# A change to a kernel

A Trainium2 kernel in raw Bass. Each change is traced through the code before it is run; then its result is given, and at the end why.

## The inputs

From the reference program:

~~~python
D_MODEL = 1024
BATCH = 1
SEQ = 256
DEPTH = 2
HEAD_DIM = 64
HEADS_PER_GROUP = 4
GROUP_WIDTH = HEADS_PER_GROUP * HEAD_DIM
N_MIXERS = 4
D_MIX = N_MIXERS * GROUP_WIDTH
MLA_Q_RANK = 192
MLA_KV_RANK = 128
MLA_NOPE_DIM = HEAD_DIM
MLA_ROPE_DIM = 32
MLA_V_DIM = HEAD_DIM
ROPE_THETA = 10000.0
Q_BLOCK = 128
MOBA_BLOCK = 256
MOBA_TOPK = 3
MOBA_Q_CHUNK = 32
CONV_WIDTH = 31
NUM_BUCKETS = 32
MAX_DISTANCE = 1024
NORM_EPS = 1e-6
COLS_MLA = MLA_Q_RANK + MLA_KV_RANK + MLA_ROPE_DIM
COLS_SB = 3 * GROUP_WIDTH
COLS_MOBA = 3 * GROUP_WIDTH
COLS_CONV = 2 * GROUP_WIDTH
COLS_GATE = D_MIX
D_IN_PROJ = COLS_MLA + COLS_SB + COLS_MOBA + COLS_CONV + COLS_GATE
SPLITS = [COLS_MLA, COLS_MLA + COLS_SB, COLS_MLA + COLS_SB + COLS_MOBA,
          COLS_MLA + COLS_SB + COLS_MOBA + COLS_CONV]
CHUNK = 64
N_MIXERS_2 = 2
GLA_HEADS = 4
GLA_DK = D_MODEL // 2
GLA_DV = D_MODEL
GLA_DK_HEAD = GLA_DK // GLA_HEADS
GLA_DV_HEAD = GLA_DV // GLA_HEADS
GLA_GATE_RANK = 16
MAX_REL = 128
def setup_inputs(seed=0):
    out = dict(first_inputs(seed))
    for name, value in second_inputs(seed + 1).items():
        if name != "x":
            out[name + "_2"] = value
    return out
def setup_inputs(seed=0):
    import zlib
    import numpy as np
    out = dict(_drawn_inputs(seed))
    spreads = {}
    factors = {'mla_q_norm_g': 5.222,
     'mla_kv_norm_g': 2.984,
     'conv_ln_b': 3.386,
     'gla_b_gk_2': 7.111,
     'gla_g_norm_2': 23.59,
     'att_b_in_2': 7.52,
     'att_rel_bias_2': 5.903}
    for name, (base, spread) in spreads.items():
        noise = np.random.default_rng([zlib.crc32(name.encode()), seed]).standard_normal(out[name].shape)
        drawn = base * np.exp(spread * noise) if base else spread * noise
        out[name] = __import__('jax').numpy.asarray(drawn.astype(out[name].dtype))
    for name, factor in factors.items():
        out[name] = (out[name] * factor).astype(out[name].dtype)
    return out
~~~

## The kernel

This version passes the check below. Parts that the changes do not touch are left out, as marked.

~~~python
from contextlib import ExitStack
import math
import concourse.bass as bass
from concourse import mybir
import numpy as np
F32 = mybir.dt.float32
U32 = mybir.dt.uint32
I32 = mybir.dt.int32
ALU = mybir.AluOpType
ACT = mybir.ActivationFunctionType
P = 128
S = 256
NT = S // P
D = 1024
KC = D // P
DEPTH = 2
EPS = 1e-6
ROOT_GUESS = 0x5F3759DF
H = 4
# ... lines 20 to 29 left out
UNIT = 2048
SLOTS = 6
# ... lines 32 to 39 left out
(U_MLA0, U_MLA1, U_CA, U_CG, U_BQ, U_BK, U_V0, U_V1, U_CQ, U_CK, U_G0, U_G1, U_G2, U_G3,
 U_O0, U_O1, U_O2, U_O3) = W_AT
# ... lines 42 to 52 left out
ALPHA = (2.0 * DEPTH) ** 0.25
LN_EPS = 1e-5
ATT_H = 16
GROUPS = 16
B_ADA, B_LNG, B_LNB, B_GN, B_QK = 0, 64, 88, 112, 120
NCOLB = 136
ARENA = 21104
AG = 9
NG = 16 + AG
N_GLA = DEPTH * U1
N_FF0 = N_GLA + NG
# ... lines 64 to 74 stand in the diff
        self.sem, self.per = sem, per
    def at(self, layer, k):
        return layer * self.per + k if self.per else k
class Chain:
    def __init__(self, eng, sem):
        self.eng, self.sem, self.n = eng, sem, 0
    def do(self, ins):
        ins.then_inc(self.sem, 1)
        self.n += 1
    def pass_waits(self):
        self.eng.sem_inc(self.sem, 1)
        self.n += 1
    def sync(self, back=0):
        self.eng.wait_ge(self.sem, self.n - back)
def build(nc, x, units, cols, small, post_g, consts, onehot, rel_bias, ccol, crow_in, colb_in, ada_rows,
          ln_rows, low_in, gk_in, att_line, v_row, out):
    with ExitStack() as ctx:
# ... lines 92 to 97 left out
        psum = ctx.enter_context(nc.psum_tensor("bank", [P, 8 * 512], F32))
        bank = [psum[:, 512 * i:512 * (i + 1)] for i in range(8)]
        G, A = bank[:4], bank[4:]
# ... lines 101 to 106 left out
        raw = sb("raw", [P, SLOTS, UNIT])
        xt = sb("xt", [P, NT, D])
# ... lines 109 to 111 left out
        yT = sb("yT", [P, KC, S])
        ada = sb("ada", [P, 2 * D])
        acc = sb("acc", [P, DEPTH, 4 * KC])
# ... lines 115 to 143 left out
        bst = sb("bst", [P, NT, 12])
        bag = sb("bag", [P, NT, 2])
        eps, eps_x = sb("eps", [P, 1]), sb("eps_x", [P, 1])
        pre = sb("pre", [P, DEPTH, KC])
        ssx, ssy, ybias, yneg = sb("ssx", [P, NT]), sb("ssy", [P, 2 * NT]), sb("ybias", [P, NT]), sb("yneg", [P, NT])
        root, neg, inv, err, rst = (sb(n, [P, NT]) for n in ("root", "neg", "inv", "err", "rst"))
# ... lines 150 to 193 left out
        at = views()
        at(NCOL + NSMALL + D + H * S)
        mu_cn, ct_qn = at(NT * MLA_IN + NT * (QR + KVR)), at(3 * S + NT * H * QD)
        OUT_W = DEPTH * [[[lbeta[:, 0:D], nl[:, 0:D], flat3(qT), flat3(kT)],
                 [flat4(qkB), flat4(qkC), mu_cn[:, 0:D], ct_qn[:, 0:D]]]]
        OUT_D = DEPTH * [[[b.rearrange("p (k n) -> p k n", k=2) for b in (
# ... lines 200 to 202 left out
        OUT_S = [ct_qn[:, D:D + 512], flat4(kn)[:, 0:512], flat3(th), flat4(va)]
        view2 = views()
        gate_row = view2(3, D)
# ... lines 206 to 208 left out
        ytmp = view2(NT, D)
# ... lines 210 to 212 left out
        state = view3(3, H, S)
        la, las = (state[:, i].rearrange("p h s -> p (h s)").rearrange("p (t d) -> p t d", t=NT) for i in range(2))
        cum = state[:, 2]
        epos, eneg, eend = view3(H, S), view3(H, S), view3(H, S)
        qf, qb, kf, kb, ke = (view3(H, S) for _ in range(5))
        ken = view3(NT, H, P)
        vg = yT.rearrange("p k s -> p (k s)").rearrange("p (t d) -> p t d", t=NT)
        att = view3(H, NT, P)
# ... lines 221 to 236 left out
        used = [sem(f"used{i}") for i in range(SLOTS)]
# ... lines 238 to 277 left out
        y_ready = event("y_ready", 5)
        conv_ready = event("conv_ready", 2)
        cvp_ready = event("cvp_ready", 3)
# ... lines 281 to 288 left out
        modc_used, coef_ready, gate_used = event("modc_used", 2), event("coef_ready", 2), event("gate_used", 2)
        tp_ready = event("tp_ready", 4)
        y_part, eps_ready = sem("y_part"), sem("eps_ready")
        var_ready, root_ready = event("var_ready", NT), event("root_ready", NT)
# ... lines 293 to 299 left out
        og_psum, og_sq, og_ready, ogp_ready, yg_ready = (sem(n) for n in (
            "og_psum", "og_sq", "og_ready", "ogp_ready", "yg_ready"))
# ... lines 302 to 306 left out
        GATE_ROW = {(0, 0): 0, (0, 1): 1, (1, 0): 0, (1, 1): 2}
        wsum = yT[:].rearrange("p a b -> p (a b)").rearrange("p (i n) -> p i n", i=4)
        wsum_last = gateT[:].rearrange("p a b -> p (a b)").rearrange("p (i n) -> p i n", i=4)
        usum = [b[:].rearrange("p a b -> p (a b)").rearrange("p (i k n) -> p i k n", i=4, k=4) for b in (ytmp, gateT)]
        SB = G + A[1:4]
        OUT_PARTS = ((0, slice(0, D)), (1, slice(0, 512)), (1, slice(512, D)))
# ... lines 313 to 315 left out
        asum = [b.rearrange("p (i k n) -> p i k n", i=4, k=4) for b in (
            arena[:, stay:stay + UNIT], gateT[:].rearrange("p a b -> p (a b)"), ytmp[:].rearrange("p a b -> p (a b)"))]
# ... lines 318 to 322 left out
        MIX_SUMS = [four(flat((ytmp, gateT)[u % 2])) for u in range(7)]
        MIX_SUMS.append(four(state[:, 0:2].rearrange("p i h s -> p (i h s)")))
        MIX_BANKS = ((G[2], G[3]), (A[2], A[3]), (G[2], G[3]), (A[2], A[3]), (A[0], A[1]), (A[2], A[3]),
                     (G[0], G[1]), (G[2], G[3]))
        MIX_OUT = [[ke[:, 2 * u + c].rearrange("p (t n) -> p t n", t=NT) for c in range(2)] for u in range(2)]
        MIX_OUT += [[vg[:, :, S * u + c * P:S * u + (c + 1) * P] for c in range(2)] for u in range(4)]
        MIX_OUT += [[gateT[:, 2 * u + c].rearrange("p (t n) -> p t n", t=NT) for c in range(2)] for u in range(2)]
        mix_tmp = [b[:, 0:384].rearrange("p (i n) -> p i n", i=3) for b in (
            ken.rearrange("p t h d -> p (t h d)"), cum.rearrange("p h s -> p (h s)"))]
        msum_ready, mtsum_ready, mix_drained = (sem(n) for n in ("msum_ready", "mtsum_ready", "mix_drained"))
        w_gated, sum_ready, dev_ready = (sem(n) for n in ("w_gated", "sum_ready", "dev_ready"))
        sx, nmean = sb("sx", [P, 2 * NT]), sb("nmean", [P, NT])
# ... lines 335 to 341 stand in the diff
            eng.wait_ge(landed[n % SLOTS], 16 * (turns + n // SLOTS + 1))
        def wait_used(eng, turns, n):
            eng.wait_ge(used[n % SLOTS], turns + n // SLOTS + 1)
        N_UNITS = units.shape[0]
        block = ctx.enter_context(nc.Block())
        @block.sync
        def _(sp):
            sp.dma_start(cact[:], ccol).then_inc(ccol_in, 16)
            sp.dma_start(xt[:, 0, :], x[0, 0:P, :]).then_inc(x_in[0], 16)
            sp.dma_start(ident, consts[:, K_ID:K_ID + P]).then_inc(ident_in, 16)
            sp.dma_start(xt[:, 1, :], x[0, P:S, :]).then_inc(x_in[1], 16)
            for s in range(SLOTS):
                sp.dma_start(raw[:, s, :], units[s, :, :]).then_inc(landed[s], 16)
# ... lines 355 to 358 left out
            with sp.Fori(1, N_UNITS // SLOTS) as i:
                for s in range(SLOTS):
                    sp.wait_ge(used[s], i)
                    sp.dma_start(raw[:, s, :], units[i * SLOTS + s, :, :]).then_inc(landed[s], 16)
            for i, (t, c) in enumerate(OUT_PARTS):
                sp.wait_ge(xu_ready.sem, xu_ready.at(3, i + 1))
                sp.dma_start(out[0, t * P:(t + 1) * P, c], xt[:, t, c]).then_inc(y_out, 16)
            sp.wait_ge(y_out, 16 * len(OUT_PARTS))
        @block.gpsimd
        def _(pool):
            ch = Chain(pool, pool_step)
            pool.memset(zeros[:], 0.0).then_inc(zeros_ready, 1)
            pool.memset(eps[:], LN_EPS).then_inc(eps_ready, 1)
            pool.memset(eps_x[:], EPS).then_inc(eps_ready, 1)
            pool.memset(relb[:], 1.0).then_inc(ones_ready, 1)
            for l in range(DEPTH):
# ... lines 375 to 397 left out
            for l in range(1, DEPTH):
                layer_vectors(l)
            pool.wait_ge(x_new.sem, 2 * DEPTH + 2)
            pool.dma_start(gate_row[:].rearrange("p r d -> p (r d)"), ada_rows[:, 0:3 * D].to_broadcast([P, 3 * D])).then_inc(row_in, 16)
            pool.dma_start(ln_row[:].rearrange("p g d -> p (g d)"), ln_rows[0, :, :].to_broadcast([P, 2 * D])).then_inc(lnrow_in, 16)
            pool.memset(low[0:32, :], 1.0).then_inc(low_ones, 1)
            pool.memset(att[:], 0.0).then_inc(att_zero, 1)
# ... lines 405 to 409 left out
            pool.dma_start(gate_row[:, 0, :], ada_rows[:, 3 * D:].to_broadcast([P, D])).then_inc(row_in, 16)
            pool.dma_start(vrow[:], v_row.to_broadcast([P, D])).then_inc(line2_in, 16)
            def quad_weights(u):
                n = N_ATT + 3 + u
                w = raw[:, n % SLOTS, :].rearrange("p (k n) -> p k n", k=KC)
# ... lines 415 to 420 left out
                ch.do(pool.tensor_tensor(d[:, 2], a[0][0], a[1][0], ALU.subtract))
                ch.sync(1)
                ch.do(pool.tensor_tensor(d[:, 1], d[:, 0], a[0][0], ALU.subtract))
                ch.sync()
                pool.tensor_tensor(d[:, 3], a[0][1], d[:, 1], ALU.subtract).then_inc(asum_ready, 1)
# ... lines 426 to 457 left out
            pool.wait_ge(gate_used.sem, 4)
            n = N_FF1 + 2 * GROUPS - 1
            wait_landed(pool, 0, n)
            for c in range(2):
                w = raw[:, n % SLOTS, c * D:(c + 1) * D]
                pool.tensor_tensor(w, w, gate_row[:, GATE_ROW[1, 1], :], ALU.mult).then_inc(w_gated, 1)
        @block.scalar
        def _(act):
# ... lines 466 to 483 left out
            def x_square(l, t):
                act.wait_ge(x_new.sem, x_new.at(l, t + 1))
                ch.do(act.activation(nl[:, 0:D], xt[:, t, :], ACT.Square, accum_out=ssx[:, t:t + 1]))
# ... lines 487 to 507 left out
            def root_of(s, t):
                act.wait_ge(var_ready.sem, var_ready.at(s, t + 1))
                act.activation(root[:, t:t + 1], bag[:, t, 1:2], ACT.Sqrt, bias=eps[:]).then_inc(root_ready.sem, 1)
# ... lines 511 to 521 left out
            act.wait_ge(pre_in, 16 * DEPTH)
            layer_input(0, 0)
            for l in range(DEPTH):
# ... lines 525 to 650 left out
            act.activation(epos[:], cum[:], ACT.Exp).then_inc(decay_ready, 1)
            act.activation(eneg[:], cum[:], ACT.Exp, scale=-1.0).then_inc(decay_ready, 1)
# ... lines 653 to 658 left out
            for t in range(NT):
                act.activation(ken[:, t].rearrange("p h d -> p (h d)"), G[2 + t][:], ACT.Copy).then_inc(ken_ready, 1)
            def gates(g0):
                for g in (g0, g0 + 1):
# ... lines 663 to 666 left out
                    else:
                        wait_used(act, 0, N_GLA + GW_AT[8 + g])
# ... lines 669 to 671 left out
            for g in range(2):
                act.activation(state[:, 0, 2 * g:2 * g + 2, :], G[g][:], ACT.Copy).then_inc(st0_ready, 1)
# ... lines 674 to 722 left out
        def _(dve):
# ... lines 724 to 738 left out
            def row_unit(n, before, i, dst):
                wait_landed(dve, 0, n)
                for c in range(2):
# ... lines 742 to 752 left out
                    else:
                        ins.then_inc(used[n % SLOTS], 1)
            def column_unit(n, dst):
                wait_landed(dve, 0, n)
                ch.pass_waits()
                for c in range(2):
# ... lines 759 to 763 left out
                    else:
                        ins.then_inc(used[n % SLOTS], 1)
# ... lines 766 to 799 left out
            def head_max(h0, j, banks, bias, scale, again=False):
# ... lines 801 to 804 left out
                ch.pass_waits()
# ... lines 806 to 821 left out
            def coefficients(s):
                lay, i = s // 2, s % 2
                c = slice(16 * i, 16 * (i + 1))
                wait_used(dve, 0, (A_AT[A1 - 1], U1 + A_AT[A1 - 1], ADA_1[19], ADA_1[19])[s])
# ... lines 826 to 850 left out
            def x_scale(l, t):
# ... lines 852 to 854 left out
                dve.tensor_scalar(xs[:, t, :], xt[:, t, :], rst[:, t:t + 1], None, ALU.mult).then_inc(xs_ready.sem, 1)
# ... lines 856 to 871 left out
            def out_weights(l, half, part):
                u, w = OUT_UNITS[l][2 * half:2 * half + 2], OUT_W[l][half]
                b = [[raw[:, u[h] % SLOTS, k * D:(k + 1) * D] for h in range(2)] for k in range(2)]
                if part == 0:
                    ch.do(dve.tensor_tensor(w[0], b[0][1], b[0][0], ALU.subtract))
                    ch.sync()
                    dve.tensor_tensor(w[1], b[1][1], w[0], ALU.subtract).then_inc(ow_ready.sem, 2)
                elif part == 1:
                    dve.wait_ge(ow_ready.sem, ow_ready.at(l, 4 * half + 2))
                    dve.tensor_tensor(w[3], w[1], b[1][0], ALU.subtract).then_inc(ow_ready.sem, 1)
                else:
                    dve.tensor_tensor(w[2], b[1][1], b[0][1], ALU.subtract).then_inc(ow_ready.sem, 1)
            def out_inputs(l, half):
                d = OUT_D[l][half]
                a = [[yT[:, 4 * half + 2 * k:4 * half + 2 * k + 2, t * P:(t + 1) * P] for k in range(2)] for t in range(NT)]
                ch.do(dve.tensor_tensor(d[0], a[1][0], a[1][1], ALU.add))
                ch.do(dve.tensor_tensor(d[2], a[0][0], a[1][0], ALU.subtract))
                ch.sync(1)
                ch.do(dve.tensor_tensor(d[1], d[0], a[0][0], ALU.subtract))
                ch.sync()
                dve.tensor_tensor(d[3], a[0][1], d[1], ALU.subtract).then_inc(oi_ready.sem, 1)
            def out_sum(l, k, dst, a, b):
                dve.wait_ge(op_ready.sem, op_ready.at(l, k))
                if b is None:
                    ch.do(dve.tensor_copy(dst, a))
                else:
                    ch.do(dve.tensor_tensor(dst, a, b, ALU.add))
                ch.sync()
            def out_told(l, k, i, a, b, op=ALU.add):
                dve.wait_ge(op_ready.sem, op_ready.at(l, k))
# ... lines 902 to 906 left out
            dve.wait_ge(pre_in, 16 * DEPTH)
            for l in range(DEPTH):
# ... lines 909 to 1004 left out
                for j in range(2 * H):
# ... lines 1006 to 1028 left out
                    if j == 1:
# ... lines 1030 to 1033 left out
                        ch.pass_waits()
# ... lines 1035 to 1037 left out
                        dve.tensor_scalar(ms[:, 0:2], bag[:, :, 1], EPS, None, ALU.add).then_inc(ms_ready.sem, 1)
                    if j == 3:
                        inv_root(2 * l + 2, 2)
                        for t in range(NT):
                            dve.tensor_scalar(cnat[:, t, :], G[2][:, t * GW:(t + 1) * GW], bag[:, t, 0:1],
                                              rs[:, t:t + 1], ALU.subtract, ALU.mult).then_inc(cnat_ready.sem, 1)
# ... lines 1044 to 1060 left out
                s0, s1, s2, s3 = OUT_S
# ... lines 1062 to 1082 left out
            def gate_rows(lay):
                dve.wait_ge(row_in, 16 * (lay + 1))
                for r, (g, h, b) in enumerate(zip((0, 0, 1, 1), (0, 1, 0, 1), ROWB[lay])):
                    dve.wait_ge(modr_psum.sem, modr_psum.at(lay, 1 + r // 3))
                    row = gate_row[:, GATE_ROW[lay, g], h * 512:(h + 1) * 512]
                    ins = dve.scalar_tensor_tensor(row, b[:], 1.0, row, ALU.add, ALU.add)
                    if r % 2:
                        ins.then_inc(gate_used.sem, 1)
                    else:
                        ch.do(ins)
            def ada_unit_1(n, idx):
                part, i = idx // 4, idx % 4
                if part in (2, 5):
                    row_unit(n, ADA_1[idx - 1], i, ada[:, part // 3 * D:(part // 3 + 1) * D])
                else:
                    m = (0, 1, 3, 4).index(part)
                    column_unit(n, acc[:, 1, m * KC + 2 * i:m * KC + 2 * i + 2])
# ... lines 1100 to 1109 left out
            def residual(s, t):
# ... lines 1111 to 1121 left out
                ch.pass_waits()
                dve.bn_aggr(bag[:, t, :], bst[:, t, :]).then_inc(var_ready.sem, 1)
                dve.wait_ge(var_ready.sem, var_ready.at(s, t + 1))
# ... lines 1125 to 1134 left out
            def normed(s, t):
                inv_root_of(s, t)
                dve.tensor_scalar(xs[:, t, :], xt[:, t, :], bag[:, t, 0:1], rst[:, t:t + 1], ALU.subtract,
                                  ALU.mult).then_inc(xn_ready.sem, 1)
            def boundary(s, y_waits):
                dve.wait_ge(gate_used.sem, gate_used.at(s // 2, s % 2 + 1))
                if s == 2:
                    dve.wait_ge(xu_ready.sem, xu_ready.at(s - 1, 1))
                for h in range(2):
                    gated(s, 0, h, y_waits[h])
                residual(s, 0)
                if s % 2:
                    gated(s, 1, 0, y_waits[2])
                normed(s, 0)
                for h in range(s % 2, 2):
                    gated(s, 1, h, y_waits[2 + h])
                residual(s, 1)
                normed(s, 1)
            def last_boundary(y_waits):
                def residual_sum(t):
                    for h in range(2):
                        c = slice(h * 512, (h + 1) * 512)
                        y_waits[2 * t + h]()
                        ch.pass_waits()
                        ch.do(dve.tensor_tensor_reduce(out=xt[:, t, c], in0=G[2 * h + t][:], in1=xt[:, t, c], scale=1.0,
# ... lines 1160 to 1165 left out
                def scaled(t):
                    for u, c in OUT_PARTS:
                        if u == t:
                            ch.do(dve.scalar_tensor_tensor(xs[:, t, c], xt[:, t, c], nmean[:, t:t + 1], ln_row[:, 0, c],
                                                           ALU.add, ALU.mult))
                def finished(t):
                    o = slice(t, t + 1)
                    dve.wait_ge(dev_ready, t + 1)
                    ch.do(dve.tensor_scalar(neg[:, o], ssx[:, o], -0.5 / D, -0.5 * LN_EPS, ALU.mult, ALU.add))
                    inv_root_of(3, t)
                    for u, c in OUT_PARTS:
                        if u == t:
                            dve.scalar_tensor_tensor(xt[:, t, c], xs[:, t, c], rst[:, o], ln_row[:, 1, c], ALU.mult,
# ... lines 1179 to 1186 left out
            def y_told(s, n):
                return [lambda k=k: dve.wait_ge(y_part, Y_BASE[s] + k + 1) for k in range(n)]
            def y_used(*units):
                return [lambda n=n: wait_used(dve, 0, n) for n in units]
            def x_piece(s, i):
# ... lines 1192 to 1195 left out
                if i < 2:
                    ch.do(dve.tensor_tensor(xt[:, t, :], xs[:, t, :], ln_row[:, 0, :], ALU.mult))
                else:
                    if t == 0:
                        ch.sync()
                    ins = dve.tensor_tensor(xt[:, t, :], xt[:, t, :], ln_row[:, 1, :], ALU.add)
# ... lines 1202 to 1211 left out
            def token_sums(s, tsum, told):
# ... lines 1213 to 1215 left out
                ch.do(dve.tensor_tensor(tsum[:, 0], b[0][1], b[0][0], ALU.subtract))
                ch.do(dve.tensor_tensor(tsum[:, 2], b[1][1], b[0][1], ALU.subtract))
                ch.sync(1)
                ch.do(dve.tensor_tensor(tsum[:, 1], b[1][1], tsum[:, 0], ALU.subtract))
                ch.sync()
                dve.tensor_tensor(tsum[:, 3], b[1][0], tsum[:, 1], ALU.subtract).then_inc(told, 1)
            def up_sums(n, g):
                w = raw[:, n % SLOTS, :].rearrange("p (k n) -> p k n", k=KC)
# ... lines 1224 to 1227 left out
                ch.do(dve.tensor_tensor(u[:, 2], a[0][0], a[1][0], ALU.subtract))
                ch.sync(1)
                ch.do(dve.tensor_tensor(u[:, 1], u[:, 0], a[0][0], ALU.subtract))
                ch.sync()
                dve.tensor_tensor(u[:, 3], a[0][1], u[:, 1], ALU.subtract).then_inc(usum_ready.sem, 1)
# ... lines 1233 to 1248 left out
            def hidden_sums(s, g, k):
# ... lines 1250 to 1252 left out
                ch.do(dve.tensor_tensor(hsum[:, k, 2], a[0][0], a[1][0], ALU.subtract))
                ch.sync(1)
                ch.do(dve.tensor_tensor(hsum[:, k, 1], hsum[:, k, 0], a[0][0], ALU.subtract))
                ch.sync()
                dve.tensor_tensor(hsum[:, k, 3], a[0][1], hsum[:, k, 1], ALU.subtract).then_inc(hsum_ready.sem, 1)
            def weight_sums(n, w=wsum):
                b = [[raw[:, n % SLOTS, c * D + h * 512:c * D + (h + 1) * 512] for h in range(2)] for c in range(2)]
                wait_landed(dve, 0, n)
                ch.do(dve.tensor_tensor(w[:, 0], b[0][1], b[0][0], ALU.subtract))
                ch.do(dve.tensor_tensor(w[:, 2], b[1][1], b[0][1], ALU.subtract))
                ch.sync(1)
                ch.do(dve.tensor_tensor(w[:, 1], b[1][1], w[:, 0], ALU.subtract))
                ch.sync()
                dve.tensor_tensor(w[:, 3], w[:, 1], b[1][0], ALU.subtract).then_inc(wsum_ready.sem, 1)
            def seven_sums(last):
                p = [b[:] for b in SB]
                c = [[ytmp[:, t, h * 512:(h + 1) * 512] for h in range(2)] for t in range(NT)]
# ... lines 1270 to 1280 left out
                ch.do(dve.tensor_tensor(c[1][0], c[1][0], p[3], ALU.subtract))
                ch.sync(2)
                dve.tensor_tensor(c[0][1], c[0][1], p[2], ALU.add).then_inc(seven_ready.sem, 1)
            def half_residual(s, h):
                lay, g = s // 2, s % 2
                c = slice(h * 512, (h + 1) * 512)
                dve.wait_ge(seven_ready.sem, seven_ready.at(lay, 1))
                for t in range(NT):
                    ch.do(dve.tensor_tensor(ytmp[:, t, c], ytmp[:, t, c], gate_row[:, GATE_ROW[lay, g], c], ALU.mult))
                for t in range(NT):
                    ch.sync(1)
                    ch.do(dve.scalar_tensor_tensor(xt[:, t, c], xt[:, t, c], ALPHA, ytmp[:, t, c], ALU.mult, ALU.add))
                ch.sync()
            def groups(s, n0, per):
# ... lines 1295 to 1298 left out
                for g in range(SEVEN - 1):
# ... lines 1300 to 1310 left out
                    if per == 9:
                        ada_unit_1(ADA_1[AG + g], AG + g)
                if per == 9:
                    ada_unit_1(ADA_1[AG + SEVEN - 1], AG + SEVEN - 1)
                    coefficients(2)
                    coefficients(3)
                dve.wait_ge(gate_used.sem, gate_used.at(lay, 2))
# ... lines 1318 to 1324 left out
            def mixer_weights(u):
                n = N_GLA + GW_AT[2 + u]
                w = raw[:, n % SLOTS, :].rearrange("p (k n) -> p k n", k=KC)
# ... lines 1328 to 1330 left out
                if u >= 2:
                    wait_used(dve, 0, N_GLA + GW_AT[u])
                ch.do(dve.tensor_tensor(d[:, 0], a[1][0], a[1][1], ALU.add))
                ch.do(dve.tensor_tensor(d[:, 2], a[0][0], a[1][0], ALU.subtract))
                ch.sync(1)
                ch.do(dve.tensor_tensor(d[:, 1], d[:, 0], a[0][0], ALU.subtract))
                ch.sync()
                dve.tensor_tensor(d[:, 3], a[0][1], d[:, 1], ALU.subtract).then_inc(msum_ready, 1)
            def mixer_sums(u):
                b = [x[:].rearrange("p (i n) -> p i n", i=4) for x in MIX_BANKS[u]]
                c, o = mix_tmp[u // 3 > 0], MIX_OUT[u]
                wait_used(dve, 0, N_GLA + GW_AT[2 + u])
# ... lines 1343 to 1360 left out
            ada_unit_1(ADA_1[0], 0)
            dve.wait_ge(las_ready, 1)
            for t in range(NT):
                dve.scalar_tensor_tensor(la[:, t, :], A[t][:], 0.0, las[:, t, :], ALU.min, ALU.subtract).then_inc(la_ready, 1)
            ada_unit_1(ADA_1[1], 1)
# ... lines 1366 to 1369 left out
            for i in range(2):
                dve.wait_ge(decay_ready, 18 if i else 2)
                for g in range(2):
                    b, c = G[g][:].rearrange("p (h s) -> p h s", h=2), slice(2 * g, 2 * g + 2)
                    if i == 0:
                        for dst, e in ((qf, epos), (qb, eneg)):
                            dve.scalar_tensor_tensor(dst[:, c, :], b, GLA_SCALE, e[:, c, :], ALU.mult, ALU.mult).then_inc(qkm_ready, 1)
                    else:
                        for dst, e in ((kf, eneg), (kb, epos)):
                            dve.tensor_tensor(dst[:, c, :], ke[:, c, :], e[:, c, :], ALU.mult).then_inc(qkm_ready, 1)
                        dve.wait_ge(qkm_ready, 6 + 3 * g)
                        dve.tensor_tensor(ke[:, c, :], ke[:, c, :], eend[:, c, :], ALU.mult).then_inc(qkm_ready, 1)
# ... lines 1382 to 1386 left out
            ada_unit_1(ADA_1[2], 2)
# ... lines 1388 to 1391 left out
            ada_unit_1(ADA_1[3], 3)
# ... lines 1393 to 1395 left out
            for t in range(NT):
                dve.wait_ge(attp_ready, t + 1)
                for i, m in enumerate((lower, upper)):
                    if i:
                        dve.wait_ge(att_ready, 2 * t + 1)
                    dve.copy_predicated(att[:, :, t, :], m.unsqueeze(1).to_broadcast([P, H, P]),
                                        A[2 * t + i][:].rearrange("p (h q) -> p h q", h=H)).then_inc(att_ready, 1)
            for c, (b0, b1) in ((1, G[2:4]), (2, G[0:2])):
                dve.wait_ge(stp_ready, c + 1)
                if c == 1:
                    dve.wait_ge(st0_ready, 2)
                else:
                    dve.wait_ge(st_ready, H)
                for h in range(H):
                    e = (c + 1) * CHUNK - 1
                    dve.scalar_tensor_tensor(state[:, c, h, :], state[:, c - 1, h, :], epos[:, h, e:e + 1],
                                             (b0, b1)[h // 2][:, (h % 2) * S:(h % 2 + 1) * S], ALU.mult,
# ... lines 1413 to 1418 stand in the diff
            for t in range(NT):
# ... lines 1420 to 1435 stand in the diff
            stage_tiles(2)
            token_sums(2, tsum, quad_tsum)
            def quad_sums(u, c):
                b = [x[:].rearrange("p (i n) -> p i n", i=4) for x in QUAD_BANKS[u % 3]]
                wait_used(dve, 0, N_ATT + 3 + u)
                ch.do(dve.tensor_copy(c[:, 6], b[0][:, 0]))
                ch.sync()
                ch.do(dve.tensor_tensor(c[:, 0:5:4], c[:, 6:7].to_broadcast([P, 2, P]), b[0][:, 1:3], ALU.add))
                ch.sync()
                ch.do(dve.tensor_tensor(c[:, 5], c[:, 4], b[0][:, 3], ALU.add))
# ... lines 1446 to 1470 left out
            def four_heads(qd, more=True):
# ... lines 1472 to 1495 left out
                dve.tensor_scalar(yT[:, 2 * qd:2 * qd + 2, :], G[3][:].rearrange("p (c s) -> p c s", c=2), 1.0, None,
# ... lines 1497 to 1506 left out
            boundary(2, y_told(2, 2) + y_used(N_FF1 - 2, N_FF1 - 1))
            stage_tiles(3)
            groups(3, N_FF1, 6)
            last_boundary(y_told(3, 3) + y_used(N_FF1 + 2 * GROUPS - 1))
        @block.tensor
        def _(pe):
            def unit_t(turns, n, act_t, b):
                s = n % SLOTS
                wait_landed(pe, turns, n)
                for c in range(2):
                    for k in range(KC):
                        mm = pe.matmul(b[:, c * S:(c + 1) * S], raw[:, s, k * 256 + c * P:k * 256 + (c + 1) * P],
                                       act_t[:, k, :], start=(k == 0), stop=(k == KC - 1))
                mm.then_inc(used[s], 1)
            def unit_n(turns, n, act_t, banks, half, width=512):
                s = n % SLOTS
                wait_landed(pe, turns, n)
                for t in range(NT):
                    for k in range(4):
                        mm = pe.matmul(banks[t][:, 0:width], act_t[:, 4 * half + k, t * P:(t + 1) * P],
                                       raw[:, s, k * 512:k * 512 + width],
                                       start=(half == 0 and k == 0), stop=(half == 1 and k == 3))
                mm.then_inc(used[s], 1)
# ... lines 1530 to 1559 left out
            def first_units(l, t):
                for half, u in enumerate((U_MLA0, U_MLA1)):
                    wait_landed(pe, T1 * l, u)
                    for k in range(4):
                        if t == 1 and half == 1:
                            pe.wait_ge(ht_dve.sem, ht_dve.at(l, k + 1))
                        else:
                            pe.wait_ge(ht_act.sem, ht_act.at(l, 8 * t + 4 * half + k + 1))
                        mm = pe.matmul(A[t][:, 0:MLA_IN], hT[:, 4 * half + k, t * P:(t + 1) * P],
                                       raw[:, u % SLOTS, k * 512:k * 512 + MLA_IN],
# ... lines 1570 to 1576 stand in the diff
                b = [[[raw[:, u[h] % SLOTS, (2 * k + c) * 512:(2 * k + c + 1) * 512] for c in range(2)]
                      for h in range(2)] for k in range(2)]
                x, y = ((a[0][0], b[0][0]), (a[0][1], b[1][0]), (d[3], b[1][1]), (a[1][1], w[3]), (d[0], w[0]),
                        (d[1], w[1]), (d[2], w[2]))[j]
                for c in range(2):
                    mm = pe.matmul(OUT_BANKS[l][j][:], x[c] if isinstance(x, list) else x[:, c],
                                   y[c] if isinstance(y, list) else y[:, 512 * c:512 * (c + 1)],
                                   start=half == 0 and c == 0, stop=half == 1 and c == 1)
                    if c == 0 and free is not None:
                        mm.then_inc(used[free % SLOTS], 1)
                if half == 1:
                    mm.then_inc(op_ready.sem, 1)
# ... lines 1589 to 1591 left out
            for l in range(DEPTH):
# ... lines 1593 to 1604 left out
                for t in range(NT):
                    c = slice(t * P, (t + 1) * P)
# ... lines 1607 to 1613 left out
                for t in range(NT):
                    c = slice(t * P, (t + 1) * P)
# ... lines 1616 to 1623 left out
                unit_n(T1 * l, U_V0, hT, G[0:2], 0)
                unit_n(T1 * l, U_V1, hT, G[0:2], 1)
                pe.wait_ge(qk_ready.sem, qk_ready.at(l, 2))
                pe.wait_ge(upc_ready.sem, upc_ready.at(l, 2))
                for h in range(H):
                    r = slice(HD * (h % 2), HD * (h % 2) + HD)
# ... lines 1630 to 1632 left out
                for h in range(H):
                    r = slice(HD * (h % 2), HD * (h % 2) + HD)
# ... lines 1635 to 1661 left out
                def head_scores(j):
# ... lines 1663 to 1665 left out
                    else:
                        r = slice(HD * (h % 2), HD * (h % 2) + HD)
                        scores(8 * l, j, A[1 + j % 2], qkC[r, 0, h // 2, :], qkC[r, 1, h // 2, :])
                def head_values(j):
# ... lines 1670 to 1672 left out
                    else:
                        c = slice(GW + h * HD, GW + (h + 1) * HD)
# ... lines 1675 to 1720 left out
                for u in (U_O0, U_O1):
                    wait_landed(pe, T1 * l, u)
                out_product(l, 0, 0)
                out_product(l, 0, 1)
# ... lines 1725 to 1731 left out
                pe.wait_ge(oi_ready.sem, oi_ready.at(l, 1))
                pe.wait_ge(ow_ready.sem, ow_ready.at(l, 3))
                out_product(l, 0, 5, U_O0)
                out_product(l, 0, 4)
                out_product(l, 0, 2)
                pe.wait_ge(y_ready.sem, y_ready.at(l, 5))
                for u in (U_O2, U_O3):
                    wait_landed(pe, T1 * l, u)
                pe.wait_ge(ow_ready.sem, ow_ready.at(l, 4))
                out_product(l, 1, 0, U_O1)
                out_product(l, 1, 1)
                pe.wait_ge(oi_ready.sem, oi_ready.at(l, 2))
                pe.wait_ge(ow_ready.sem, ow_ready.at(l, 8))
                out_product(l, 1, 5, U_O2)
                out_product(l, 1, 4)
                out_product(l, 1, 2)
                out_product(l, 0, 6, U_O3)
                out_product(l, 1, 6)
                out_product(l, 0, 3)
                out_product(l, 1, 3)
            def modulation(lay):
                wait_used(pe, 0, (U1 + A_AT[3], ADA_1[23])[lay])
# ... lines 1754 to 1771 left out
            def unit_tile(s, n, b, t, after=0):
                wait_landed(pe, 0, n)
                wait_tile(s, t, after)
                for c in range(2):
                    for k in range(KC):
                        if c == 0:
                            wait_tile(s, t, k)
                        mm = pe.matmul(b[:, c * S + t * P:c * S + (t + 1) * P],
                                       raw[:, n % SLOTS, k * 256 + c * P:k * 256 + (c + 1) * P],
                                       hT[:, k, t * P:(t + 1) * P], start=(k == 0), stop=(k == KC - 1))
                if t == NT - 1:
                    mm.then_inc(used[n % SLOTS], 1)
            def seven_products(s, n, g, part=None, stop=False, wsum=wsum):
                k = g % 3
                b = [[raw[:, n % SLOTS, c * D + h * 512:c * D + (h + 1) * 512] for h in range(2)] for c in range(2)]
# ... lines 1787 to 1794 left out
                if part != 0:
# ... lines 1796 to 1801 left out
                    product(3, a[1][1], wsum[:, 3]).then_inc(used[n % SLOTS], 1)
            def up_products(s, n, g, part):
                lay = s // 2
                w = raw[:, n % SLOTS, :].rearrange("p (k n) -> p k n", k=KC)
# ... lines 1806 to 1821 left out
                else:
# ... lines 1823 to 1825 left out
                    product(2, lambda k: u[:, 3, k], lambda k: hT[:, 4 + k, P:S]).then_inc(used[n % SLOTS], 1)
            def last_group(s, n):
# ... lines 1828 to 1830 left out
                for c in range(2):
                    if c == 1:
                        pe.wait_ge(bank_free.sem, bank_free.at(s // 2, 1))
                    for i in range(KC):
                        mm = pe.matmul(A[2 * c][:, 0:S], raw[:, n % SLOTS, i * 256 + c * P:i * 256 + (c + 1) * P],
                                       hT[:, i, :], start=(i == 0), stop=(i == KC - 1))
                    mm.then_inc((last_up.sem, used[n % SLOTS])[c], 1)
# ... lines 1838 to 1842 left out
                for t in range(NT):
                    for c in range(2):
                        pe.wait_ge(hid_ready.sem, hid_ready.at(s // 2, SEVEN + 1 + c))
                        for h in range(2):
                            mm = pe.matmul(G[2 * h + t][:], hid[:, k, c, t * P:(t + 1) * P],
                                           raw[:, n % SLOTS, c * D + h * 512:c * D + (h + 1) * 512], start=c == 0, stop=c == 1)
                            if c == 1 and 2 * t + h < 3:
                                mm.then_inc(y_part, 1)
                mm.then_inc(used[n % SLOTS], 1)
# ... lines 1852 to 1874 left out
            def mixer_unit(u, free=None):
                n = N_GLA + GW_AT[2 + u]
                w = raw[:, n % SLOTS, :].rearrange("p (k n) -> p k n", k=KC)
# ... lines 1878 to 1894 left out
                product(6, lambda k: a[:, 3, k], lambda k: hT[:, 4 + k, P:S]).then_inc(used[n % SLOTS], 1)
            for t in range(NT):
                pe.wait_ge(x_new.sem, x_new.at(DEPTH, t + 1))
                transposes(0, t, xt, UB[t])
                for w in range(2):
                    unit_tile(0, N_GLA + GW_AT[w], G[w], t, 3 + 4 * w if t == 0 else 0)
                if t == 0:
                    pe.wait_ge(ob_ready.sem, ob_ready.at(DEPTH - 1, 3))
# ... lines 1903 to 1909 left out
            pe.wait_ge(gate_used.sem, 2)
# ... lines 1911 to 1927 left out
            for t in range(NT):
                for h in range(H):
                    mm = pe.transpose(G[2 + t][:, h * P:(h + 1) * P], ke[:, h, t * P:(t + 1) * P], ident)
# ... lines 1931 to 1935 left out
            for t in range(NT):
                c = slice(t * P, (t + 1) * P)
                for i, (k, q) in enumerate(((kf, qf), (kb, qb))):
# ... lines 1939 to 1941 left out
            for c, b in ((0, G[0:2]), (1, G[2:4]), (2, G[0:2])):
# ... lines 1943 to 1946 left out
                r = slice(CHUNK * (c % 2), CHUNK * (c % 2) + CHUNK)
                for h in range(H):
                    mm = pe.matmul(b[h // 2][:, (h % 2) * S:(h % 2 + 1) * S], ken[r, c // 2, h, :],
# ... lines 1950 to 1952 left out
            for t in range(NT):
# ... lines 1954 to 1956 left out
                for h in range(H):
                    o = A[2 * t + h // 2][:, (h % 2) * S:(h % 2 + 1) * S]
                    if t > 0:
                        pe.matmul(o, att[:, h, t, :], vg[:, t, h * S:(h + 1) * S], start=True, stop=False)
                    for c in range(2 * t, 2 * t + 2):
                        r = slice(CHUNK * (c % 2), CHUNK * (c % 2) + CHUNK)
                        if t == 0:
                            mm = pe.matmul(o[r, :], att[:, h, t, r], vg[:, t, h * S:(h + 1) * S], start=True, stop=c == 0)
                        if c > 0:
                            mm = pe.matmul(o[r, :], qf[:, h, c * CHUNK:(c + 1) * CHUNK], state[:, c - 1, h, :],
                                           start=False, stop=True)
                mm.then_inc(og_psum, 1)
            for g in range(2, 4):
                unit_t(0, N_GLA + GW_AT[8 + g], hT, G[g])
            pe.wait_ge(og_ready, 8)
            for q in range(4):
                if q == 2:
                    pe.wait_ge(gate_ready, 4)
                for i in range(2):
                    for t in range(NT):
# ... lines 1977 to 1997 stand in the diff
            def value_tile(qd, t):
                n = N_ATT + 3 * qd + 2
                wait_landed(pe, 0, n)
                for k in range(KC):
                    mm = pe.matmul(G[2][:, t * GW:(t + 1) * GW], hT[:, k, t * P:(t + 1) * P],
                                   raw[:, n % SLOTS, k * GW:(k + 1) * GW], start=(k == 0), stop=(k == KC - 1))
                if t == NT - 1:
                    mm.then_inc(used[n % SLOTS], 1)
            def quad_unit(u):
                n = N_ATT + 3 + u
                w = raw[:, n % SLOTS, :].rearrange("p (k n) -> p k n", k=KC)
# ... lines 2009 to 2025 left out
                product(6, lambda k: a[:, 3, k], lambda k: hT[:, 4 + k, P:S]).then_inc(used[n % SLOTS], 1)
            def out_part(n, b, t, k0, k1, start=False, stop=False):
                for k in range(k0, k1):
                    mm = pe.matmul(b[:], yT[:, k, t * P:(t + 1) * P], raw[:, n % SLOTS, (k % 4) * 512:(k % 4 + 1) * 512],
# ... lines 2030 to 2047 left out
            def four_heads(qd, more=True):
# ... lines 2049 to 2054 left out
                else:
                    pe.wait_ge(quad_drained, 9)
                    pe.wait_ge(oq_ready.sem, 2)
                    unit_n(0, N_ATT + 12, yT, G[0:2], 0)
# ... lines 2059 to 2073 left out
                else:
# ... lines 2075 to 2081 left out
                    out_part(N_ATT + 14, G[0], 0, 6, 8, stop=True).then_inc(y_part, 1)
                    out_part(N_ATT + 15, G[2], 0, 4, 8, stop=True).then_inc(y_part, 1)
                    out_part(N_ATT + 13, G[3], 1, 0, 4, start=True).then_inc(used[(N_ATT + 13) % SLOTS], 1)
                    out_part(N_ATT + 14, G[1], 1, 6, 8, stop=True).then_inc(used[(N_ATT + 14) % SLOTS], 1)
                    out_part(N_ATT + 15, G[3], 1, 4, 8, stop=True).then_inc(used[(N_ATT + 15) % SLOTS], 1)
# ... lines 2087 to 2093 left out
            pe.wait_ge(gate_used.sem, 4)
# ... lines 2095 to 2145 left out
def lay_out(i):
# ... lines 2147 to 2152 left out
    for l in range(DEPTH):
# ... lines 2154 to 2167 left out
        cols.append(np.concatenate([
# ... lines 2169 to 2174 left out
        small.append(np.concatenate([
# ... lines 2176 to 2183 left out
    part = [None] * NG
    for n, u in zip(GW_AT + GA_AT, ws + ada1[:AG]):
        part[n] = u
    units += part
    for l in range(DEPTH):
# ... lines 2189 to 2191 left out
        units.append(f1[0])
        for g in range(1, SEVEN):
            units += [f1[g], f2[g - 1]]
            if l == 0:
                units.append(ada1[AG + g - 1])
        units.append(f2[SEVEN - 1])
        if l == 0:
            units.append(ada1[AG + SEVEN - 1])
# ... lines 2200 to 2205 left out
    b_ada, b_in = i["b_ada_2"].reshape(DEPTH, 6, D), i["att_b_in_2"][0].reshape(3, D)
    ln_g, ln_b = i["ln_g_2"].reshape(2 * DEPTH, D), i["ln_b_2"].reshape(2 * DEPTH, D)
# ... lines 2208 to 2223 left out
def kernel(**inputs):
# ... lines 2225 to 2228 left out
    args = [nc.dram_tensor(n, a.shape, F32, kind="ExternalInput").ap() for n, a in arrays.items()]
    args.append(nc.dram_tensor("out_dram", (1, S, D), F32, kind="ExternalOutput").ap())
    build(nc, *args)
    return run(nc, [arrays], core_ids=[0]).results[0]["out_dram"]
~~~

## The check

Each version is built for the chip and then run in the instruction-level simulator with its race detector on. The run must end, and the outputs must be finite and agree with the reference within bounds. A version can fail by a data race, a semaphore race, a deadlock, NaN or inf, wrong values, a read of memory that it has not written, or a refusal by the build. The simulator fills memory that was never written with NaN and refuses most reads of bytes that still belong to an earlier tile. The race detector takes semaphore waits and drains, with what follows from them, as order. Queue order serves between TensorE's matmuls and transposes, except in the row-tile case below; on another engine it does not order a compute instruction's write after an earlier compute instruction's read, whatever the distance. It also counts as data races, when nothing orders them, two engines on one PSUM bank and 32-partition quadrant, reads included; two matmuls from different row tiles of one tiling mode into one bank and quadrant; and two Pool instructions in which different Q7 cores both read or both write the same 16 partitions, the cores being counted from each operand's start partition. A wait on an engine's compute instruction covers its earlier compute instructions. Most reads of SBUF or PSUM bytes last written under another tensor's name are refused, padding included.

## Change 1, to the kernel above

~~~diff
--- before.py
+++ after.py
@@ -64,11 +64,11 @@
 N_ATT = N_FF0 + 2 * GROUPS + 15
 N_FF1 = N_ATT + 16
 SEVEN = GROUPS - 1
-GW_AT = [w + w // 2 for w in range(12)] + [NG - 4 + w for w in range(4)]
-GA_AT = [3 * a + 2 for a in range(6)] + [18 + a for a in range(AG - 6)]
+GW_AT = [w + w // 2 for w in range(12)] + [18 + w for w in range(4)]
+GA_AT = [3 * a + 2 for a in range(6)] + [22 + a for a in range(AG - 6)]
 ADA_1 = [N_GLA + n for n in GA_AT] + [N_FF0 + 3 + 3 * g for g in range(SEVEN - 1)] + [N_FF0 + 2 + 3 * (SEVEN - 1)]
 RE = 2 * DEPTH
-Y_BASE = (0, 2, 5, 7)
+Y_BASE = (0, 0, 3, 5)
 HE = 8 * DEPTH
 class Event:
     def __init__(self, sem, per):
@@ -335,7 +335,14 @@
         dump = tsum.rearrange("p i k n -> p (i k n)")[:, 0:D]
         ow_ready, oi_ready, op_ready, ob_ready = (event(*e) for e in (
             ("ow_ready", 8), ("oi_ready", 2), ("op_ready", 7), ("ob_ready", 4)))
-        OUT_UNITS = DEPTH * [(U_O0, U_O1, U_O2, U_O3)]
+        OUT_UNITS = DEPTH * [(U_O0, U_O1, U_O2, U_O3)] + [tuple(N_GLA + GW_AT[12 + w] for w in range(4))]
+        MIXER = DEPTH
+        row = lambda b: b.rearrange("p h s -> p (h s)")
+        two = lambda b: [b[:, i].rearrange("p (k n) -> p k n", k=2) for i in range(H)]
+        OUT_W.append([[row(kf), row(kb), row(qb), row(ke)],
+                      [row(eneg), row(eend), ken.rearrange("p t h d -> p (t h d)"), row(epos)]])
+        OUT_D.append([two(att.rearrange("p h t q -> p h (t q)")), two(qf)])
+        MIX_S = [state[:, i // 2, i % 2 * 2:i % 2 * 2 + 2].rearrange("p h s -> p (h s)") for i in range(4)]
         OUT_BLOCKS = ((0, 0), (0, 1), (1, 1), (1, 0))
         out_block = [gateT[:].rearrange("p a b -> p (a b)")[:, 512 * i:512 * (i + 1)] for i in range(4)]
         def wait_landed(eng, turns, n):
@@ -1413,6 +1420,10 @@
                                              ALU.add).then_inc(st_ready, 1)
             for a in (4, 5):
                 ada_unit_1(ADA_1[a], a)
+            for n in OUT_UNITS[MIXER][0:2]:
+                wait_landed(dve, 0, n)
+            out_weights(MIXER, 0, 0)
+            out_weights(MIXER, 0, 1)
             dve.wait_ge(og_sq, 8)
             dve.tensor_scalar(ms[:], ss[:], 1.0 / S, EPS, ALU.mult, ALU.add).then_inc(ms_ready.sem, 1)
             inv_root(RE + 1, 8)
@@ -1420,16 +1431,56 @@
                 for h in range(H):
                     dve.tensor_scalar(xs[:, t, h * S:(h + 1) * S], A[2 * t + h // 2][:, (h % 2) * S:(h % 2 + 1) * S],
                                       rs[:, 4 * t + h:4 * t + h + 1], None, ALU.mult).then_inc(og_ready, 1)
+            out_weights(MIXER, 0, 2)
+            for n in OUT_UNITS[MIXER][2:4]:
+                wait_landed(dve, 0, n)
+            out_weights(MIXER, 1, 0)
             for q in range(4):
                 dve.wait_ge(ogp_ready, q + 1)
                 for i in range(2):
                     c = 2 * q + i
                     dve.scalar_tensor_tensor(yT[:, c, :], G[q][:, i * S:(i + 1) * S], colb[:, B_GN + c:B_GN + c + 1],
                                              gateT[:, c, :], ALU.mult, ALU.mult).then_inc(yg_ready, 1)
-            for a in (6, 7, 8):
+                if q % 2:
+                    dve.wait_ge(yg_ready, 2 * q + 2)
+                    out_inputs(MIXER, q // 2)
+            out_weights(MIXER, 1, 1)
+            out_weights(MIXER, 1, 2)
+            for a in (6, 7):
                 ada_unit_1(ADA_1[a], a)
+            def mixer_block(k, told, a, b, op=ALU.add):
+                t, h = OUT_BLOCKS[k]
+                c = slice(512 * h, 512 * (h + 1))
+                dve.wait_ge(op_ready.sem, op_ready.at(MIXER, told))
+                ch.do(dve.tensor_tensor(ytmp[:, t, c], a, b, op))
+                ch.sync()
+                ch.do(dve.tensor_tensor(ytmp[:, t, c], ytmp[:, t, c], gate_row[:, GATE_ROW[0, 0], c], ALU.mult))
+                ch.sync()
+                ch.do(dve.scalar_tensor_tensor(xt[:, t, c], xt[:, t, c], ALPHA, ytmp[:, t, c], ALU.mult, ALU.add))
+                ch.sync()
+                ch.do(dve.bn_stats(bst[:, t, 6 * h:6 * h + 6], xt[:, t, c]))
+            def mixer_variance(t):
+                ch.sync()
+                ch.pass_waits()
+                dve.bn_aggr(bag[:, t, :], bst[:, t, :]).then_inc(var_ready.sem, 1)
+                dve.wait_ge(var_ready.sem, var_ready.at(0, t + 1))
+                ch.do(dve.tensor_scalar(neg[:, t:t + 1], bag[:, t, 1:2], -0.5, -0.5 * LN_EPS, ALU.mult, ALU.add))
+            s0, s1, s2, s3 = MIX_S
+            dve.wait_ge(gate_used.sem, gate_used.at(0, 1))
+            out_sum(MIXER, 1, s0, A[0][:], None)
+            mixer_block(0, 2, s0, G[0][:])
+            out_sum(MIXER, 3, s1, s0, A[3][:])
+            out_sum(MIXER, 4, s3, s1, A[1][:])
+            mixer_block(1, 5, s3, G[2][:])
+            mixer_variance(0)
+            normed(0, 0)
+            out_sum(MIXER, 6, s2, s1, A[2][:])
+            mixer_block(2, 6, s2, A[1][:])
+            mixer_block(3, 7, s2, G[1][:], ALU.subtract)
+            mixer_variance(1)
+            normed(0, 1)
             up_sums(N_FF0 + 1, 1)
-            boundary(0, y_told(0, 2) + y_used(N_GLA + GW_AT[14], N_GLA + GW_AT[15]))
+            ada_unit_1(ADA_1[8], 8)
             stage_tiles(1)
             groups(1, N_FF0, 9)
             boundary(1, y_told(1, 3) + y_used(N_ATT - 1))
@@ -1570,7 +1621,7 @@
                                        start=(half == 0 and k == 0), stop=(half == 1 and k == 3))
                     if t == NT - 1:
                         mm.then_inc(used[u % SLOTS], 1)
-            OUT_BANKS = DEPTH * [(A[3], G[0], G[1], A[1], A[2], A[0], G[2])]
+            OUT_BANKS = DEPTH * [(A[3], G[0], G[1], A[1], A[2], A[0], G[2])] + [(A[0], G[0], G[2], G[1], A[1], A[3], A[2])]
             def out_product(l, half, j, free=None):
                 u, d, w = OUT_UNITS[l][2 * half:2 * half + 2], OUT_D[l][half], OUT_W[l][half]
                 a = [[[yT[:, 4 * half + 2 * k + c, t * P:(t + 1) * P] for c in range(2)] for k in range(2)] for t in range(NT)]
@@ -1977,21 +2028,32 @@
                         mm = pe.transpose(G[q][:, i * S + t * P:i * S + (t + 1) * P],
                                           xs[:, t, (2 * q + i) * P:(2 * q + i + 1) * P], ident)
                 mm.then_inc(ogp_ready, 1)
-            for w in range(2):
-                pe.wait_ge(yg_ready, 4 * w + 4)
-                unit_n(0, N_GLA + GW_AT[12 + w], yT, G[2 * w:2 * w + 2], 0)
-            n = N_GLA + GW_AT[14]
-            for i in range(2):
-                wait_landed(pe, 0, n + i)
-            for t in range(NT):
-                for h in range(2):
-                    for k in range(4):
-                        mm = pe.matmul(G[2 * h + t][:], yT[:, 4 + k, t * P:(t + 1) * P],
-                                       raw[:, (n + h) % SLOTS, k * 512:(k + 1) * 512], start=False, stop=k == 3)
-                    if t == 0:
-                        mm.then_inc(y_part, 1)
-                    else:
-                        mm.then_inc(used[(n + h) % SLOTS], 1)
+            pe.wait_ge(yg_ready, 4)
+            u = OUT_UNITS[MIXER]
+            for n in u[0:2]:
+                wait_landed(pe, 0, n)
+            out_product(MIXER, 0, 0)
+            out_product(MIXER, 0, 1)
+            pe.wait_ge(oi_ready.sem, oi_ready.at(MIXER, 1))
+            pe.wait_ge(ow_ready.sem, ow_ready.at(MIXER, 3))
+            out_product(MIXER, 0, 5, u[0])
+            out_product(MIXER, 0, 4)
+            pe.wait_ge(yg_ready, 8)
+            out_product(MIXER, 0, 2)
+            for n in u[2:4]:
+                wait_landed(pe, 0, n)
+            pe.wait_ge(ow_ready.sem, ow_ready.at(MIXER, 4))
+            out_product(MIXER, 1, 0, u[1])
+            out_product(MIXER, 1, 1)
+            pe.wait_ge(oi_ready.sem, oi_ready.at(MIXER, 2))
+            pe.wait_ge(ow_ready.sem, ow_ready.at(MIXER, 8))
+            out_product(MIXER, 1, 5, u[2])
+            out_product(MIXER, 1, 4)
+            out_product(MIXER, 1, 2)
+            out_product(MIXER, 0, 6, u[3])
+            out_product(MIXER, 1, 6)
+            out_product(MIXER, 0, 3)
+            out_product(MIXER, 1, 3)
             pe.wait_ge(zeros_ready, 1)
             net(1, N_FF0, 9)
             modulation(1)
~~~

### Trace

1. Hunks, in order.
 - `GW_AT`, `GA_AT`: output units move to 18..21, modulation units 6..8 to 22..24. `Y_BASE` loses two counts.
 - `MIXER`, `OUT_UNITS`, `OUT_W`, `OUT_D`, `MIX_S`: third entry over kf, kb, qb, ke, eneg, eend, ken, epos, att, qf, state.
 - DVE: out_weights and out_inputs placed among the gate work; `boundary(0, …)` replaced by out_sum, mixer_block, mixer_variance; `ada_unit_1(ADA_1[8], 8)` moves later.
 - PE: `OUT_BANKS` third entry (A0, G0, G2, G1, A1, A3, A2); the direct product becomes fourteen out_product calls.

2. Unit table. The first twelve entries of GW_AT are 0,1,3,4,6,7,9,10,12,13,15,16, then 18..21. GA_AT is 2,5,8,11,14,17, then 22,23,24. All 25 places are filled once, and `zip(GW_AT + GA_AT, ws + ada1[:AG])` uses the same lists. The old loops read units 12, 13 as K half 0 with column halves 0, 1, and 14, 15 as K half 1. out_product takes `OUT_UNITS[l][2 * half:2 * half + 2]` indexed by h, with `(2 * k + c) * 512` as K block. The layouts match.

3. Does the seven-product scheme sum correctly? Half 1 runs j = 0,1,5,4,2,6,3, so counts 1..7 mean A0, G0, A3, A1, G2, A2, G1. DVE: s0 = A0 at 1; block 0 = s0+G0 at 2; s1 = s0+A3 at 3; s3 = s1+A1 at 4; block 1 = s3+G2 at 5; s2 = s1+A2 and block 2 = s2+A1 at 6; block 3 = s2−G1 at 7.
 Algebra: w0 = b01−b00, w1 = b11−w0, w2 = b11−b01, w3 = w1−b10; d0 = a10+a11, d1 = d0−a00, d2 = a00−a10, d3 = a01−d1. Block (1,1) is a00b00+d1w1+d2w2+d0w0, the Winograd form. Block (1,0) subtracts a11·w3, matching `ALU.subtract`, and block (0,1) adds d3·b11. The values hold.

4. Semaphore counts. ow_ready for MIXER starts at 16: parts give 2, 3, 4, then 6, 7, 8. Part 1 of half 1 waits `4 * half + 2` = 6. PE waits 3, 4, 8. oi_ready waits 5 and 6 follow q = 1 and q = 3. y_part: boundary 1 starts at 0 with three increments, boundary 2 at 3 with two, boundary 3 at 5. The two removed increments and `y_told(0, 2)` went together. var_ready at (0, t+1) still gets one increment per t. Every count agrees.

5. Can the ring deadlock? DVE waits for units 18, 19, which need 12 and 13 used. Those are gate units g = 0, 1; only g = 2, 3 stand after the og products, so the first two are issued at left-out lines. DVE has no printed obligation to them after st_ready.
 Units 20, 21 need 14 (ada 4, done) and 15 (gate 2, issued by PE before its `og_ready` wait). Units 22, 23 need 16 and 17. Unit 24 needs 18, freed at `out_product(MIXER, 0, 5, u[0])`; its DVE read is now after the mixer. up_sums at unit 26 needs 20, freed at `out_product(MIXER, 1, 5, u[2])`. No printed cycle appears.

6. Are the raw slots freed too early? u[0] is released after ow_ready 3; part 2 of half 0 reads only `b[1][1]`, `b[0][1]`, both from u[1]. u[1] is released after ow_ready 4. u[2] is released after 8, and the remaining (1,4), (1,2) need w0 and b11 of u[3]. u[3] is released at (0,6), after (1,2). Each is freed once.

7. Do new writes overtake old readers? kf, kb, ke, qb were read by PE for attention or transposes; DVE has waited `attp_ready` for both t, and a wait covers earlier PE work. ken: `stp_ready` 3. att and qf: written after `og_sq` 8, which follows the og products. eneg and eend were read by DVE itself; their products went through qkm_ready to the attention products. epos was last read in the state update, covered by PE's st_ready use and then og_sq. state gets s0..s3 after that too. xs in normed was read by the ogp transposes, covered by `ogp_ready` 4. gateT in up_sums comes after `yg_ready` 8.

8. PSUM during the products. A banks were last read by the xs scaling, before any yg. G0, G1 need `yg_ready` 4, which PE waits; G2 is written by (0,2) after `yg_ready` 8. DVE reads each bank only after its final op_ready increment. All seven banks differ, so each start flag clears only its own bank.

9. What follows while tile 1 is unread? After normed(0,0) DVE still reads A1, A2 and G1. PE reaches `net(1, N_FF0, 9)`, gated by xn_ready for tile 0 in some left-out form. Formerly G1 and G3 were the unread ones. The banks of the net's first transposes are left out. In the mixer's own start, `transposes(0, t, xt, UB[t])` ran while the layer's later banks A1, A2, G2 could be unread; the new table leaves exactly A0, A3, G0, G2, G3 free after normed(0,0). This is consistent, not proved. `pe.wait_ge(zeros_ready, 1)` precedes the net, and whatever bank uses zeros is unseen.

10. Row reuse. Pool's DMA into `gate_row[:, 0, :]` replaces the row mixer_block reads; its wait is at left-out lines. normed still raises xn_ready and var_ready is still raised, so a wait on either holds.

11. Local chains. mixer_block syncs after each dependent write; mixer_variance syncs before bn_aggr and waits var_ready before neg. Shapes: `[P, 2, 128]` for d, `[P, 1024]` for w, `[P, 512]` for sums; each DVE instruction reads at most one PSUM tensor. Legal.

12. Weighing: no fault is found in printed lines. The riskiest access is DVE's late read of A1, A2, G1 against the net's first writes; no printed line closes it fully, though `OUT_BANKS` appears chosen for it. The riskiest new write, out_inputs into att and qf, is closed by `dve.wait_ge(og_sq, 8)`. The forecast is a pass, with a PSUM race as the main alternative.

Verdict before the run: it passes the check (chance of passing: 66 in 100).

### Result

The version passed the check. It also gave the right result on a Trainium2 chip.

## Why change 1 passed

A near version failed with a data race:

~~~text
PsumBankConflict: PSUM bank conflict (core 0): DVE READ(bank) and the earlier PE WRITE(bank) both use PSUM bank 2, partitions 0-31, and nothing orders them: the earlier instruction is PE instruction #705 and engine DVE is only synchronized with PE instructions through #699.
Prior Instruction I-5071 :  PE Matmult out=[dt.float32@bank_set+1024:[[4096, 128], [1, 512]]] in=[dt.float32@raw_set+3584:[[12288, 128], [1, 512]], dt.float32@arena_set+14609:[[21104, 128], [1, 128]]] start_tensor_calc=False stop_tensor_calc=False tile_size=(128, 128) tile_position=(0, 0) 
[cut]
~~~

From that version to this one:

~~~diff
--- before.py
+++ after.py
@@ -1622,5 +1622,5 @@
                     if t == NT - 1:
                         mm.then_inc(used[u % SLOTS], 1)
-            OUT_BANKS = DEPTH * [(A[3], G[0], G[1], A[1], A[2], A[0], G[2]), (A[0], G[0], G[2], G[1], A[1], A[3], A[2])]
+            OUT_BANKS = DEPTH * [(A[3], G[0], G[1], A[1], A[2], A[0], G[2])] + [(A[0], G[0], G[2], G[1], A[1], A[3], A[2])]
             def out_product(l, half, j, free=None):
                 u, d, w = OUT_UNITS[l][2 * half:2 * half + 2], OUT_D[l][half], OUT_W[l][half]
~~~

The mixer shares `out_product` with both layers, so `OUT_BANKS[l]` must keep the old bank order for l = 0 and 1 and give the new one only at `MIXER`, which is 2. The line `DEPTH * [...] + [...]` does that: old, old, new. The mixer's DVE code then reads A0, G0, A3, A1, G2, A2, G1 in the order in which half 1 finishes them.

The near version put both tuples inside `DEPTH * [...]`. With DEPTH = 2 the list becomes old, new, old, new, so layer 1 gets the new order and the mixer the old one.

The message fits layer 1. Its output offset 1024 is bank 2, G[2]. Its operands are `raw` and `arena` with neither start nor stop, which is the second matmul of product 2 in half 0, `(d[3], b[1][1])`. Only the new tuple sends product 2 to G[2]; the old one uses G[1]. The DVE read is not named; it is likely a layer-1 read of G[2] placed for the old order.

The rule comes from the check and the PSUM page: two engines on one bank and quadrant need an order between them. The near version was not run on a chip.

The trace in hindsight. The forecast was right. Steps 3, 4 and 8 decided it: the product-to-bank mapping, the `op_ready` counts 1 to 7 and the order of bank reuse agree with the code when recounted. Step 1 calls the new tuple a "third entry", which is correct, but no step tests that entries 0 and 1 stay old, the point on which the near version failed. Step 9 rested on left-out lines, the bank of the net's first transposes; the pass settles that doubt for the simulator's check. Step 10's wait before the `gate_row` DMA was also left out, and step 5's gate units 0 and 1 stood at left-out lines; the pass settles these as well.

To carry over. When a table indexed by layer gains an entry for a new caller, expand the list expression and check every index: while their reads and waits stay as they are, the old callers must keep the PSUM banks around which those reads were ordered.
